# A change to a kernel

A Trainium2 kernel in Tile. Each change is traced through the code before it is run; then its result is given, and at the end why.

## The inputs

From the reference program:

~~~python
D_MODEL = 1024
BATCH = 1
SEQ = 2048
DEPTH = 2
N_A_LAYERS = DEPTH // 2
N_B_LAYERS = DEPTH - N_A_LAYERS
LRU_WIDTH = D_MODEL * 3 // 2
LRU_BLOCKS = 16
LRU_BLOCK_W = LRU_WIDTH // LRU_BLOCKS
CONV_WIDTH = 4
LRU_C = 8.0
N_Q_HEADS = 16
N_KV_HEADS = 2
GROUP = N_Q_HEADS // N_KV_HEADS
HEAD_DIM = 64
ATT_WIDTH = N_Q_HEADS * HEAD_DIM
WINDOW = 128
BLOCK = 128
EPS = 1e-6
kernel_name = "yoco_rglru_swa_sink_alibi_trunk"
_drawn_inputs = setup_inputs
def setup_inputs(seed: int = 0) -> dict:
    key = jax.random.key(seed)
    ks = jax.random.split(key, 20)
    nA, nB, R, D = N_A_LAYERS, N_B_LAYERS, LRU_WIDTH, D_MODEL
    f32 = jnp.float32
    nrm = lambda k, shape, s: jax.random.normal(k, shape, f32) * s
    x = jax.random.normal(ks[0], (BATCH, SEQ, D), f32)
    a_norm_g = 1.0 + nrm(ks[1], (nA, D), 0.02)
    a_w_in = nrm(ks[2], (nA, D, 2 * R), D ** -0.5)
    a_conv_w = nrm(ks[3], (nA, CONV_WIDTH, R), CONV_WIDTH ** -0.5)
    a_conv_b = nrm(ks[4], (nA, R), 0.01)
    a_gate_r_w = nrm(ks[5], (nA, LRU_BLOCKS, LRU_BLOCK_W, LRU_BLOCK_W), LRU_BLOCK_W ** -0.5)
    a_gate_r_b = nrm(ks[6], (nA, R), 0.01)
    a_gate_i_w = nrm(ks[7], (nA, LRU_BLOCKS, LRU_BLOCK_W, LRU_BLOCK_W), LRU_BLOCK_W ** -0.5)
    a_gate_i_b = nrm(ks[8], (nA, R), 0.01)
    a8 = jax.random.uniform(ks[9], (nA, R), f32, 0.9, 0.999)
    a0 = a8 ** (1.0 / LRU_C)
    a_lambda = jnp.log(a0) - jnp.log1p(-a0)
    a_w_out = nrm(ks[10], (nA, R, D), R ** -0.5)
    kv_norm_g = 1.0 + nrm(ks[11], (D,), 0.02)
    w_kv = nrm(ks[12], (D, 2 * N_KV_HEADS * HEAD_DIM), D ** -0.5)
    k_norm_g = 1.0 + nrm(ks[13], (HEAD_DIM,), 0.02)
    b_norm_g = 1.0 + nrm(ks[14], (nB, D), 0.02)
    b_w_in = nrm(ks[15], (nB, D, 2 * ATT_WIDTH), D ** -0.5)
    q_norm_g = 1.0 + nrm(ks[16], (nB, HEAD_DIM), 0.02)
    sinks = nrm(ks[17], (nB, N_Q_HEADS), 0.5)
    b_w_out = nrm(ks[18], (nB, ATT_WIDTH, D), ATT_WIDTH ** -0.5)
    return {"x": x, "a_norm_g": a_norm_g, "a_w_in": a_w_in, "a_conv_w": a_conv_w,
            "a_conv_b": a_conv_b, "a_gate_r_w": a_gate_r_w, "a_gate_r_b": a_gate_r_b,
            "a_gate_i_w": a_gate_i_w, "a_gate_i_b": a_gate_i_b, "a_lambda": a_lambda,
            "a_w_out": a_w_out, "kv_norm_g": kv_norm_g, "w_kv": w_kv, "k_norm_g": k_norm_g,
            "b_norm_g": b_norm_g, "b_w_in": b_w_in, "q_norm_g": q_norm_g, "sinks": sinks,
            "b_w_out": b_w_out}
def setup_inputs(seed=0):
    import zlib
    import numpy as np
    out = dict(_drawn_inputs(seed))
    spreads = {}
    factors = {'a_norm_g': 5.232,
     'a_gate_r_b': 8.0,
     'a_gate_i_b': 8.0,
     'kv_norm_g': 8.0,
     'k_norm_g': 8.0,
     'b_norm_g': 8.0,
     'q_norm_g': 8.0,
     'sinks': 64.0}
    for name, (base, spread) in spreads.items():
        noise = np.random.default_rng([zlib.crc32(name.encode()), seed]).standard_normal(out[name].shape)
        drawn = base * np.exp(spread * noise) if base else spread * noise
        out[name] = __import__('jax').numpy.asarray(drawn.astype(out[name].dtype))
    for name, factor in factors.items():
        out[name] = (out[name] * factor).astype(out[name].dtype)
    return out
~~~

## The kernel

This version passes the check below. Parts that the changes do not touch are left out, as marked.

~~~python
import itertools
import math
from contextlib import ExitStack
import numpy as np
import concourse.bass as bass
import concourse.tile as tile
from concourse import mybir
from concourse.masks import make_identity
from concourse._compat import with_exitstack
F32 = mybir.dt.float32
F16 = mybir.dt.float16
BF16 = mybir.dt.bfloat16
I32 = mybir.dt.int32
U32 = mybir.dt.uint32
AF = mybir.ActivationFunctionType
ALU = mybir.AluOpType
AX = mybir.AxisListType
P = 128
S = 2048
D = 1024
R = 1536
NB = S // P
KD = D // P
KR = R // P
CH = 512
NCH = S // CH
NTRI = 4
HEADS = 16
HD = 64
EPS = 1e-6
GCOLS = 480
NEG = -3.0e38
LEAD = 25852
PAIR, GAPS = 440, (1000, 800)
TIMES = ((3400, 2618, 5141, 853), (3000, 7453, 7241, 5986), (0, 3400, 8541, 853), (0, 853, 853, 7653))
RANK = (4, 4, 0, 1, 0, 5, 1, 5, 4, 1, 3, 3, 5, 1)
RATE = (3, 3, 3, 2)
LATE = (0, 0, 0, 300, -100, 200)
F2AHEAD = 200
LO_POOL = (1, 2)
AHEAD = (200, 200, 200)
X_RING = (0, 1, 4)
HL_RING = (2, 3, 5)
LN2_15 = 15.0 * math.log(2.0)
ACT_, DVE_, POOL_, SP_ = range(4)
WAKE = 60
class Flag:
    def __init__(self, plan):
        self.plan, self.t, self.queue = plan, None, []
    def set(self):
        self.t = self.plan.now
        for chain, rank in self.queue:
            self.plan.step(chain, rank, self.t)
class Plan:
    def __init__(self):
        self.now = 0.0
        self.free = [0.0] * 4
        self.port = [0.0] * 4
        self.table = None
        self.asks = []
        self.n = 0
    def go(self, chain, rank):
        self.step(chain, rank, self.now + WAKE)
    def step(self, chain, rank, t):
        now, self.now = self.now, t
        r = next(chain, None)
        while r is not None and not isinstance(r, Flag) and r[0] is None:
            self.n += 1
            self.asks.append((t + r[1], rank, self.n, chain, (None, 0)))
            self.now = now
            return
        if isinstance(r, Flag):
            if r.t is None:
                r.queue.append((chain, rank))
            else:
                self.n += 1
# ... lines 77 to 81 left out
    def begin(self, ask):
        t, rank, n, chain, r = ask
        e = r[0]
        if e is None:
            return t
        t = max(t, self.free[e])
        if len(r) > 2 and r[2]:
            t = max(t, self.port[DVE_ + POOL_ - e])
        if len(r) > 3 and self.table not in (None, r[3]):
            t += 1280
        return t
# ... lines 93 to 123 left out
        assert all(h is None for h in heads), "the plan is stuck"
@with_exitstack
def trunk(ctx, tc, x, wA, gw, par, gains, woA, wkv, wB, woB, vec, alib, out):
    nc = tc.nc
    act, dve, pool, pe = nc.scalar, nc.vector, nc.gpsimd, nc.tensor
    cp = ctx.enter_context(tc.tile_pool(name="cp", bufs=1))
    wp = ctx.enter_context(tc.tile_pool(name="wp", bufs=1))
    xk = ctx.enter_context(tc.tile_pool(name="xk", bufs=1))
    xpool = ExitStack()
    xp = xpool.enter_context(tc.tile_pool(name="xn", bufs=1))
    tmp = [xp]
    dr = ctx.enter_context(tc.tile_pool(name="dr", bufs=1, space=bass.MemoryType.DRAM))
    psA = ExitStack()
    tpb = [2]
    psum = [psA.enter_context(tc.tile_pool(name="psA", bufs=1, space=bass.MemoryType.PSUM))]
    id16 = xp.tile([P, P], F16, name="id16")
    make_identity(nc, id16)
    id32 = xp.tile([P, P], F32, name="id32")
    make_identity(nc, id32)
    ones = cp.tile([P, P], F32, name="ones")
    dve.memset(ones, 1.0)
    mhalf = cp.tile([P, HEADS], F32, name="mhalf")
    dve.memset(mhalf, -0.5)
    gain = xp.tile([P, 3 * KD], F32, name="gain")
    nc.scalar.dma_start(gain, gains)
    gabs = xp.tile([P, 3 * KD], F32, name="gabs")
    dve.scalar_tensor_tensor(gabs, gain, -1.0, gain, ALU.mult, ALU.max)
    pr = xp.tile([P, KR, 8], F32, name="pr")
    yD = dr.tile([NB, P, KR, P], F32, name="yD")
    x1D = dr.tile([NB, P, D], F32, name="x1D")
    def pst(shape, dt, tag, name, bufs):
        return psum[0].tile(shape, dt, tag=tag, name=name, bufs=bufs)
    cnt = [0]
    def uniq(s):
        cnt[0] += 1
        return f"{s}_{cnt[0]}"
    def f2_turn(mx, n):
        tp = pst([n, P], F32, "tp", uniq("f2t"), 2)
        pe.transpose(tp, mx, id32)
        return tp
    def f2_round(tp, n):
        m1 = xp.tile([n, 1], F32, tag="f2m", name=uniq("f2m"), bufs=2)
        dve.tensor_reduce(m1, tp, AX.X, ALU.max)
        m2 = xp.tile([n, 1], F32, tag="f2n", name=uniq("f2n"), bufs=2)
        dve.tensor_scalar(m2, m1, 1e-30, None, ALU.max)
        m3 = xp.tile([n, 1], F32, tag="f2o", name=uniq("f2o"), bufs=2)
        dve.tensor_scalar(m3.bitcast(U32), m2.bitcast(U32), 0x7F800000, None, ALU.bitwise_and)
        dg = xp.tile([n, n], F32, tag="f2d", name=uniq("f2d"), bufs=2)
        dve.tensor_scalar(dg, id32[:n, :n], m3, None, ALU.mult)
        return dg
    def f2_back(dg, n):
        bp = pst([P, n], F32, "tp", uniq("f2b"), 2)
        pe.matmul(bp, ones[:n, :], dg, start=True, stop=True)
        return bp
    def floor2(mx, n, keep):
        with tc.high_priority(offset=F2AHEAD):
            dve.tensor_copy(keep, f2_back(f2_round(f2_turn(mx, n), n), n))
    def floor2_apart(mx, n, keep, t1, t2):
        for _ in range(t1):
            yield 1
        with tc.issue_after(lastmm[0].ins):
            tp = f2_turn(mx, n)
        yield 1
        dg = f2_round(tp, n)
        for _ in range(t2):
            yield 1
        with tc.issue_after(lastmm[0].ins):
            bp = f2_back(dg, n)
        dve.tensor_copy(keep, bp)
    lastmm = [None]
    def col(name, n=1):
        return tmp[0].tile([P, n], F32, tag=f"{name}{n}", name=uniq(name), bufs=2)
    def mm(o, lhsT, rhs, start, stop):
        lastmm[0] = pe.matmul(o, lhsT, rhs, start=start, stop=stop, skip_group_check=True)
    cb2 = xp.tile([P, 2], F32, name="cb2")
    cneg = xp.tile([P, KR], F32, name="cneg")
    chalf = xp.tile([P, KR], F32, name="chalf")
    def conv_bounds():
        cabs = xp.tile([P, KR, 5], F32, name="cabs")
        dve.scalar_tensor_tensor(cabs, pr[:, :, 0:5], -1.0, pr[:, :, 0:5], ALU.mult, ALU.max)
        csum = xp.tile([P, KR], F32, name="csum")
        dve.tensor_reduce(csum, cabs[:, :, 0:4], AX.X, ALU.add)
        cmx = xp.tile([P, 2], F32, name="cmx")
        dve.tensor_reduce(cmx[:, 0:1], csum, AX.X, ALU.max)
        dve.tensor_reduce(cmx[:, 1:2], cabs[:, :, 4], AX.X, ALU.max)
        floor2(cmx, 2, cb2)
    def decay():
        nlam = xp.tile([P, KR], F32, name="nlam")
        lamv = pr[:, :, 7]
        dve.tensor_scalar(nlam, lamv, -1.0, None, ALU.mult)
        nal = xp.tile([P, KR], F32, name="nal")
        dve.tensor_tensor(nal, nlam, lamv, ALU.min)
        ee = xp.tile([P, KR], F32, name="ee")
        act.activation(ee, nal, AF.Exp)
        e2 = xp.tile([P, KR], F32, name="e2")
        dve.tensor_scalar(e2, ee, 2.0, None, ALU.add)
        e3 = xp.tile([P, KR], F32, name="e3")
        dve.reciprocal(e3, e2)
        sv = xp.tile([P, KR], F32, name="sv")
        dve.tensor_tensor(sv, ee, e3, ALU.mult)
        s2 = xp.tile([P, KR], F32, name="s2")
        dve.tensor_tensor(s2, sv, sv, ALU.mult)
        hn = xp.tile([P, KR], F32, name="hn")
# ... lines 227 to 231 left out
        sp = xp.tile([P, KR], F32, name="sp")
# ... lines 233 to 236 left out
    def wtile(name):
        return wp.tile([P, 2, 3072], F16, tag="W", name=name, bufs=4)
    def absmax_rows(src, nk, gcol, dest):
        a = col("amx", nk)
        dve.tensor_reduce(a, src, AX.X, ALU.max, apply_absolute_value=True)
        dve.tensor_tensor(a, a, gabs[:, gcol : gcol + nk], ALU.mult)
        dve.tensor_reduce(dest, a, AX.X, ALU.max)
    def row_scales(nk, gcol, inv):
        gs = col("gs", nk)
        dve.tensor_scalar(gs, gain[:, gcol : gcol + nk], inv, 16384.0, ALU.mult, ALU.mult)
        return gs
    def split_flat(src, scale, hi, lo):
        act.activation(hi, src, AF.Copy, scale=scale)
        dve.scalar_tensor_tensor(lo, src, scale, hi, ALU.mult, ALU.subtract)
    def rstd10(ss, eng):
        var = col("var")
        eng.tensor_scalar(var, ss, 1.0 / D, EPS, ALU.mult, ALU.add)
        rs = col("rs")
        pool.tensor_tensor(rs, var, mhalf[:, 0:1], ALU.pow)
        r10 = col("r10")
        eng.tensor_scalar(r10, rs, 1024.0, None, ALU.mult)
        return r10
    def normalize(xb, hi, lo, rs=pool):
        ss = col("ss")
        act.activation(lo.bitcast(BF16), xb, AF.Square, accum_out=ss)
        split_flat(xb, rstd10(ss, rs), hi, lo)
    def transpose_to(parts, dest):
        for w in range(2):
            tp = pst([P, KD, P], F16, "tp", uniq("xt"), tpb[0])
            for k in range(KD):
                pe.transpose(tp[:, k], parts[w][:, k * P : (k + 1) * P], id16)
            if w == 0:
                act.copy(dest[:, w], tp)
            else:
                dve.tensor_copy(dest[:, w], tp)
    def flip(src, dest):
        nc.sync.dma_start_transpose(dest, src)
    def run_side(side, n, late=0):
        with tc.high_priority(offset=-late):
            for _ in range(n):
                if next(side, None) is None:
                    return
    def drain(g):
        for _ in g or ():
            pass
    PASSES = ((0, 0), (0, 1), (1, 0))
    p1pool = ExitStack()
    p1 = p1pool.enter_context(tc.tile_pool(name="p1", bufs=1, side="right"))
    ymx = xp.tile([P, NCH, KR], F32, name="ymx")
    xnT = [(xk if c > 1 else xp).tile([P, 2 * KD * CH], F16, name=f"xnT{c}") for c in range(NCH)]
    xnV = [t.rearrange("p (w k n) -> p w k n", w=2, k=KD) for t in xnT]
    uhist = xp.tile([P, KR, 3], F32, name="uhist")
    hlast = xp.tile([P, KR], F32, name="hlast")
    def stx(name, shape, dt=F32):
        return p1.tile(shape, dt, tag="st", name=uniq(name), bufs=3)
    def load_x(c, b, dst):
        nc.sync.dma_start(dst, x[c * CH + b * P : c * CH + (b + 1) * P, :])
    def turn_x(c, b, parts):
        transpose_to(parts, xnV[c][:, :, :, b * P : (b + 1) * P])
    def xparts():
        return tuple(p1.tile([P, D], F16, tag=f"ri{w}", name=uniq("xri"), bufs=4) for w in range(2))
    def load_ring(p):
        if p < NB - 4:
            load_x(1 + p // 4, p % 4, xb0[X_RING[p % 3]])
    def norm_chunk(c):
        for b in range(CH // P):
            p = 4 * (c - 1) + b
            if p:
                load_ring(p + 2)
                yield 1
            t = xb0[HL_RING[p % 3]].bitcast(F16)
            normalize(xb0[X_RING[p % 3]], t[:, 0:D], t[:, D : 2 * D])
            flip(t, xnV[c].rearrange("p w k n -> p (w k) n")[:, :, b * P : (b + 1) * P])
            yield 1
    def load_part(g, part, h, t):
        c0 = part * R + g * 384
        nc.sync.dma_start(t, wA[:, c0 : c0 + 384].rearrange("(k p) c -> p k c", p=P)[:, 4 * h : 4 * h + 4])
    def part_loads(g, part):
        st = [stx("st", [P, 4, 384]) for _ in range(2)]
        for h in range(2):
            load_part(g, part, h, st[h])
        return st
    def part_max(st, m):
        mx = col("mx", 2)
        for h in range(2):
            absmax_rows(st[h], 4, 4 * h, mx[:, h : h + 1])
            yield 1
        dve.tensor_reduce(m, mx, AX.X, ALU.max)
    def split_part(part, W, st, pw):
        inv = col("inv")
        dve.reciprocal(inv, pw)
        gs = row_scales(KD, 0, inv)
        w = wtile(uniq("w")).rearrange("p a (k c) -> p a k c", k=KD)
        W["w%d" % part], W["p%d" % part] = w, pw
        for k in range(KD):
            split_flat(st[k // 4][:, k % 4], gs[:, k : k + 1], w[:, 0, k], w[:, 1, k])
            if k % 2:
                yield 1
    def gates_load(g):
        st = stx("gst", [P, 2 * GCOLS])
        nc.sync.dma_start(st, gw[g])
        return st
    def split_gates(W, st, pw):
        inv = col("inv")
        dve.reciprocal(inv, pw)
        sc = col("gsc")
        dve.tensor_scalar(sc, inv, 16384.0, None, ALU.mult)
        w = p1.tile([P, 2, 2, GCOLS], F16, tag="gw", name=uniq("gw"), bufs=2)
        for i in range(2):
            split_flat(st[:, i * GCOLS : (i + 1) * GCOLS], sc, w[:, 0, i], w[:, 1, i])
            yield 1
        W["gt"], W["pg"] = w, pw
    def scales_x(g, W):
# ... lines 350 to 362 left out
        cw = xp.tile([P, 3, 5], F32, tag="cwS", name=uniq("cwS"), bufs=2)
# ... lines 364 to 368 left out
    def scales_g(W):
        rsc = col("rsc")
        dve.tensor_scalar(rsc, W["pb"], W["pg"], 2.0**-28, ALU.mult, ALU.mult)
        gsc = col("gsc2")
        dve.tensor_scalar(gsc, W["p1"], 2.0**-24, None, ALU.mult)
        W["rsc"], W["gsc"] = rsc, gsc
    def prep(g, W):
# ... lines 376 to 395 left out
        scales_g(W)
    def proj(w, j, c, name):
        o = pst([P, CH], F32, "mm", name, 6)
        n = 0
        for wi, xi in PASSES:
            for k in range(KD):
                mm(o, w[:, wi, k, j * P : (j + 1) * P], xnV[c][:, xi, k, :], n == 0, n == 3 * KD - 1)
                n += 1
        return o
# ... lines 405 to 420 left out
    def unit(g, c, W):
        xs, hls, gss = [], [], []
        b3 = p1.tile([P, 2, CH], F16, tag="b3", name=uniq("b3"), bufs=2)
        def inx(j):
            t = 3 * g + j
            o = first[j] if first else proj(W["w0"], j, c, uniq("pu"))
            with tc.high_priority(offset=AHEAD[0]):
                u = p1.tile([P, CH + 3], F32, tag="u", name=uniq("u"), bufs=3)
# ... lines 429 to 435 left out
                xc = p1.tile([P, CH], F32, tag="xc", name=uniq("xc"), bufs=4)
# ... lines 437 to 440 left out
                hl = p1.tile([P, 2, CH], F16, tag="hl", name=uniq("hl"), bufs=4)
# ... lines 442 to 447 left out
        def ing(j):
            o = proj(W["w1"], j, c, uniq("pg"))
            with tc.high_priority(offset=AHEAD[1]):
                gs = p1.tile([P, CH], F32, tag="gs", name=uniq("gs"), bufs=4)
                act.activation(gs, o, AF.Silu, scale=W["gsc"])
            gss.append(gs)
        def gate(w):
# ... lines 455 to 464 left out
            for j in range(3):
                t = 3 * g + j
                v = p1.tile([P, CH], F32, tag=f"ri{w}", name=uniq("ri"), bufs=4)
# ... lines 468 to 471 left out
        def decayed(ra):
            qs = []
            for j in range(3):
                t = 3 * g + j
                q = p1.tile([P, CH], F32, tag="q", name=uniq("q"), bufs=3)
# ... lines 477 to 484 left out
        def recur(j, a, i, q):
            t = 3 * g + j
            dve.scalar_tensor_tensor(i, xs[j], W["isig"], i, ALU.mult, ALU.mult)
            dve.scalar_tensor_tensor(q, a, 1.0, q, ALU.add, ALU.mult)
            dve.tensor_tensor(i, i, q, ALU.mult)
            h = p1.tile([P, CH], F32, tag="h", name=uniq("h"), bufs=2)
            init = 0.0 if c == 0 else hlast[:, t : t + 1]
            dve.tensor_tensor_scan(h, a, i, init, ALU.mult, ALU.add)
            if c + 1 < NCH:
                pool.tensor_copy(hlast[:, t : t + 1], h[:, CH - 1 : CH])
            return h
        def emit_y(j, h):
            t = 3 * g + j
            gs = gss[j]
            dve.tensor_tensor(gs, h, gs, ALU.mult)
            dve.tensor_reduce(ymx[:, c, t : t + 1], gs, AX.X, ALU.max, apply_absolute_value=True)
            pool.dma_start(
                yD[4 * c : 4 * c + 4, :, t, :].rearrange("b p n -> p b n"),
                gs.rearrange("p (b n) -> p b n", n=P),
            )
# ... lines 505 to 546 left out
    def first_side():
        m = col("m", 2)
        yield from part_max(st0[2:4], m[:, 0:1])
        dve.tensor_reduce(m[:, 1:2], g0, AX.X, ALU.max, apply_absolute_value=True)
        pw = col("pw1", 2)
        floor2(m, 2, pw)
        yield from split_part(1, W0, st0[2:4], pw[:, 0:1])
        load_ring(2)
        yield from split_gates(W0, g0, pw[:, 1:2])
        decay()
        scales_g(W0)
    def ahead(loads, n):
        q, loads = [], list(loads)
        for _ in range(len(loads)):
            while len(q) <= n and loads:
                q.append(loads.pop(0)())
            yield q.pop(0)
    def wo_load(k):
        st = stx("wst", [P, D])
        nc.sync.dma_start(st, woA[k * P : (k + 1) * P, :])
        return st
    def wo_tiles():
        return ahead([lambda k=k: wo_load(k) for k in range(KR)], 2)
    def w_out_scale():
        omx = xp.tile([P, KR], F32, name="omx")
        tiles = wo_tiles()
# ... lines 573 to 582 left out
        iwo = xp.tile([P, 1], F32, name="iwo")
# ... lines 584 to 586 left out
    def w_out_prep(q):
        w = wtile(uniq("wo")).rearrange("p a (k c) -> p a k c", k=3)
        wo.append(w)
        for k in range(3):
            st = next(wos)
            yield 1
            split_flat(st, swo, w[:, 0, k], w[:, 1, k])
    def y_scales(c0, c1):
        n = c1 - c0
        ym = col("ym", n)
        dve.tensor_reduce(ym, ymx[:, c0:c1], AX.X, ALU.max)
        yield from floor2_apart(ym, n, py[:, c0:c1], 4, 6)
        iy = col("iy", n)
        dve.reciprocal(iy, py[:, c0:c1])
        dve.tensor_scalar(sy[:, c0:c1], iy, 16384.0, None, ALU.mult)
        if c1 == NCH:
            dve.tensor_scalar(cA[:, c0:c1], py[:, c0:c1], pwo, 2.0**-28, ALU.mult, ALU.mult)
    pwo = xp.tile([P, 1], F32, name="pwo")
    swo = xp.tile([P, 1], F32, name="swo")
    py, sy, cA = (xp.tile([P, NCH], F32, name=n) for n in ("py", "sy", "cA"))
    W = W0
    for g in range(NTRI):
# ... lines 609 to 633 left out
        W = Wn
# ... lines 635 to 637 left out
    bw = ctx.enter_context(tc.tile_pool(name="bw", bufs=1, side="right", reuse_waits="tile"))
    wq = [bw.tile([P, 2, 2, 2 * D], F16, name=f"wq{i}") for i in range(4)]
    wk = bw.tile([P, 2, KD, 256], F16, name="wk")
    vecs = bw.tile([P, 144], F32, name="vecs")
    xT = [bw.tile([P, 2 * KD, P], F16, name=f"xT{i}") for i in range(2)]
    nc.sync.dma_start(vecs, vec)
    pBs = bw.tile([P, 4], F32, name="pBs")
    pB = {k: pBs[:, i : i + 1] for i, k in enumerate(("kv", "q", "g", "o"))}
    swb = bw.tile([P, 1], F32, name="swb")
# ... lines 647 to 654 left out
        yh = [xnT[b % 2][:, h0 + i * KR * P : h0 + (i + 1) * KR * P] for i in range(2)]
# ... lines 656 to 675 left out
    def bstage():
        stg[0] += 1
        i = stg[0] % 4
        return xnT[3].bitcast(F32)[:, i * D : (i + 1) * D]
    def load_kv(i):
        st = bstage().rearrange("p (k c) -> p k c", k=4)
        nc.sync.dma_start(st, wkv.rearrange("(k p) c -> p k c", p=P)[:, 4 * i : 4 * i + 4])
        return st
    def load_row(w, k, c0):
        st = bstage()
        nc.sync.dma_start(st, w[k * P : (k + 1) * P, c0 : c0 + D])
        return st
# ... lines 688 to 690 left out
    def prep_B():
        mx = col("bmx", 2)
        m4 = col("m", 4)
        mq = xp.tile([P, 3, KD], F32, name="mq")
# ... lines 695 to 704 left out
        tiles = ahead(kv_loads + wB_loads, 3)
# ... lines 706 to 715 left out
        gsb = [xp.tile([P, KD], F32, name=f"gsb{h}") for h in range(2)]
# ... lines 717 to 731 left out
    ws = wspool.enter_context(tc.tile_pool(name="ws", bufs=1))
    def orow(wi, k):
        i = 2 * (k % 4) + wi
        return xnT[2 + k // 4][:, i * D : (i + 1) * D]
    def ws_load(k):
        st = ws.tile([P, D], F32, tag="ws", name=uniq("ws"), bufs=2)
        nc.sync.dma_start(st, woB[k * P : (k + 1) * P, :])
        return st
    def prep_out():
        for k, st in enumerate(ahead([lambda k=k: ws_load(k) for k in range(KD)], 1)):
            yield 1
            split_flat(st, swb, orow(0, k), orow(1, k))
            yield 1
    side = itertools.chain(y_scales(2, NCH), prep_B(), prep_out())
    for b in range(NB):
        for _ in out_block(b):
            run_side(side, 2 if b else 0, LATE[5])
        if b == NB - 3:
            drain(side)
            fx = ws.tile([P, D], F32, tag="ws", name="fx", bufs=2)
            nc.sync.dma_start(fx, x1D[0])
            fh = ws.tile([P, D], F32, tag="ws", name="fh", bufs=2).bitcast(F16)
            normalize(fx, fh[:, 0:D], fh[:, D : 2 * D])
            flip(fh, xT[0])
    wspool.close()
    xpool.close()
    psA.close()
    psum[0] = ctx.enter_context(tc.tile_pool(name="psB", bufs=1, space=bass.MemoryType.PSUM, reuse_waits="tile"))
    p3 = ctx.enter_context(tc.tile_pool(name="p3", bufs=1, reuse_waits="tile"))
    tmp[0] = p3
    wA_, wB_, wC_, ppx = (wtile(n).rearrange("p a b -> p (a b)") for n in ("sq", "qy", "gg", "ppx"))
    sS = wA_[:, 0 : 4 * D].bitcast(F32).rearrange("p (h n) -> p h n", h=HEADS)
    qnS = wA_[:, 4 * D : 6 * D].bitcast(F32).rearrange("p (h d) -> p h d", h=HEADS)
    qhS = wB_[:, 0 : 2 * D].rearrange("p (h r d) -> p h r d", h=HEADS, r=2)
    yS = wB_[:, 2 * D : 4 * D].bitcast(F32)
    yhl = wB_[:, 4 * D : 6 * D]
    dummy = p3.tile([P, 2 * 512], F16, name="dummy")
    pool.memset(dummy, 0.0)
    gsS = [wC_[:, 2 * i * D : 2 * (i + 1) * D].bitcast(F32) for i in range(2)]
    ph1 = p3.tile([P, 2 * D], F16, name="ph1")
    phS = [t.rearrange("p (w h n) -> p w h n", w=2, h=8) for t in (wC_[:, 4 * D : 6 * D], ph1)]
    xhl = ppx[:, 0 : 2 * D]
    pTs = [ppx[:, 2 * n * D : 2 * (n + 1) * D].rearrange("p (w h n) -> p w h n", w=2, h=8) for n in (1, 2)]
    gg = p3.tile([P, HD], F32, name="gg")
    dve.scalar_tensor_tensor(gg, vecs[:, 0:64], 0.125, vecs[:, 64:128], ALU.mult, ALU.mult)
    ggm = p3.tile([P, 1], F32, name="ggm")
    dve.tensor_reduce(ggm, gg, AX.X, ALU.max, apply_absolute_value=True)
    dve.tensor_scalar(ggm, ggm, 2.0**-20, None, ALU.max)
    pgg = p3.tile([P, 1], F32, name="pgg")
    dve.tensor_scalar(pgg.bitcast(U32), ggm.bitcast(U32), 0x7F800000, None, ALU.bitwise_and)
    igg = p3.tile([P, 1], F32, name="igg")
    dve.reciprocal(igg, pgg)
    gk = p3.tile([P, HD], F32, name="gk")
    dve.tensor_scalar(gk, gg, igg, 2048.0, ALU.mult, ALU.mult)
    qsc = p3.tile([P, HEADS], F32, name="qsc")
    ssc = p3.tile([P, HEADS], F32, name="ssc")
    for h in range(0, HEADS, 2):
        pool.memset(qsc[:, h : h + 2], 2.0 ** (4 + h // 2))
        pool.memset(ssc[:, h : h + 2], 2.0 ** -(15 + h // 2))
    dve.tensor_scalar(ssc, ssc, pgg, None, ALU.mult)
    iss = p3.tile([P, 1], F32, name="iss")
    dve.tensor_scalar(iss, igg, 2.0**15, None, ALU.mult)
    al = p3.tile([P, 2 * P], F32, name="al")
    nc.sync.dma_start(al, alib)
    dve.tensor_scalar(al, al, iss, None, ALU.mult)
    negt = p3.tile([P, P], F32, name="negt")
    pool.affine_select(negt, ones, [[1, P]], ALU.is_gt, 0.0, base=0, channel_multiplier=-1)
    mask = p3.tile([P, P], I32, name="mask")
    dve.tensor_copy(mask, negt)
    dve.tensor_scalar(negt, negt, NEG, None, ALU.mult)
    def eps_of(key, name):
        i = p3.tile([P, 1], F32, name=name + "i")
        dve.reciprocal(i, pB[key])
        e = p3.tile([P, 1], F32, name=name)
        dve.tensor_scalar(i, i, 2.0**24, None, ALU.mult)
        dve.tensor_tensor(e, i, i, ALU.mult)
        dve.tensor_scalar(e, e, EPS, None, ALU.mult)
        return e
    epsk = eps_of("kv", "epsk")
    epsq = eps_of("q", "epsq")
    gscB = p3.tile([P, 1], F32, name="gscB")
    dve.tensor_scalar(gscB, pB["g"], 2.0**-24, None, ALU.mult)
    cB = p3.tile([P, 1], F32, name="cB")
    dve.tensor_scalar(cB, pB["o"], pB["kv"], 2.0**-31, ALU.mult, ALU.mult)
    st = [dict() for _ in range(NB)]
    bsf = lambda n: slice(8 * n, 8 * n + 8)
    flag = lambda: Flag(plan)
    plan = Plan()
    F = {k: [flag() for _ in range(NB)] for k in ("x1", "xT", "kT", "vt", "qT", "gs", "yT", "yfree", "q", "proj", "out")}
    H = {k: [flag() for _ in range(2 * NB)] for k in ("s", "cut", "pT", "pU", "sums", "gsr", "pv")}
    ring = {"mm": [], "s": [], "po": []}
    def slot(kind, bufs):
        r = ring[kind]
        return [r[-bufs]] if len(r) >= bufs else []
    def taken(kind):
        ring[kind].append(flag())
        return ring[kind][-1]
    def proj3(o, xt, w, n0, n1, nk=KD):
        d = 4 * (n1 - n0) / 2.4
        i = 0
        for xi, wi in PASSES:
            for k in range(nk):
                if i and i % 4 == 0:
                    yield [], d
                mm(o[0], xt[:, xi * nk + k, :], w(wi, k)[:, n0:n1], i == 0, i == 3 * nk - 1)
                i += 1
    def product(need, shape, xt, w, n0, n1, nk, then):
        yield need + slot("mm", 3), 4 * (n1 - n0) / 2.4
        o = [pst(shape, F32, "mm", uniq("pm"), 3)]
        free = taken("mm")
        yield from proj3(o, xt, w, n0, n1, nk)
        then(o[0], free)
    def qrow(wi, k):
        return wq[k // 2][:, wi, k % 2, :]
    def kvrow(wi, k):
        return wk[:, wi, k, :]
    def project(b):
        xt = xT[b % 2]
        yield from product([F["xT"][b]], [P, 256], xt, kvrow, 0, 256, KD, lambda o, f: plan.go(kv_chain(b, o, f), RANK[3]))
        st[b]["qparts"] = [flag() for _ in range(2)]
        for n in range(2):
            yield from product(
                [], [P, CH], xt, qrow, n * CH, n * CH + CH, KD, lambda o, f, n=n: plan.go(q_part(b, n, o, f), RANK[4])
            )
        plan.go(q_chain(b), RANK[5])
    def project_gate(b):
        xt = xT[b % 2]
        st[b]["gs"] = gsS[b % 2]
        st[b]["gparts"] = [flag() for _ in range(2)]
        for n in range(2):
            yield from product(
                [],
                [P, CH],
                xt,
                qrow,
                D + n * CH,
                D + n * CH + CH,
                KD,
                lambda o, f, n=n: plan.go(g_part(b, n, o, f), RANK[6]),
            )
        F["proj"][b].set()
    def finish(b):
        d = st[b]
        parts = d["parts"]
        nk = KD // parts
        for p in range(parts):
            for n in range(2):
                yt = d["yTt"][:, 2 * p * nk : 2 * (p + 1) * nk]
                yield from product(
                    [],
                    [P, CH],
                    yt,
                    lambda wi, k: orow(wi, p * nk + k),
                    n * CH,
                    n * CH + CH,
                    nk,
                    lambda o, f, n=n, p=p: plan.go(x_add(b, n, p, o, f), RANK[7]),
                )
            if p + 1 < parts:
                yield [d["yTp"]], 0
        F["out"][b].set()
    def scores(b, n):
        d = st[b]
        yield [F["qT"][b], F["kT"][b]], 0
        if n == 0:
            for k in ("rl", "lsum", "mr", "mt", "bi", "sk"):
                d[k] = col(k, HEADS)
            d["parts"] = 2 if b == NB - 1 else 1
        qT, kt = d["qT"], d["kT"]
        left = [4]
        for hp in range(4 * n, 4 * n + 4):
            yield slot("s", 3), PAIR
            o = pst([P, 2, 2 * P], F32, "s", uniq("s"), 3)
            free = taken("s")
            for i in range(2):
                h = 2 * hp + i
                for w in range(2):
                    mm(o[:, i], qT[:, h], kt[:, h // 8, w].rearrange("p r n -> p (r n)"), w == 0, w == 1)
            plan.go(evacuate(b, n, hp, o, free, left), RANK[0])
            yield GAPS[0]
        H["s"][2 * b + n].set()
    def values(b, n):
        d = st[b]
        i = 2 * b + n
        yield [F["vt"][b], H["pT"][i]], 0
        plan.go(scale_gate(b, n), RANK[1])
        vt = d["vt"]
        for q4 in range(2):
            for k, p in enumerate((pTs[n], phS[n])):
                yield (slot("po", 2) if k == 0 else [H["pU"][i]]), 300
                if k == 0:
                    o = pst([P, 4, 2, HD], F32, "po", uniq("po"), 2)
                    free = taken("po")
                for w in range(2):
                    for j in range(4):
                        h = 4 * q4 + j
                        of = o[:, j, 0] if w else o[:, j].rearrange("p a d -> p (a d)")
                        v = vt[:, k, n, 0] if w else vt[:, k, n].rearrange("p a d -> p (a d)")
                        mm(of, p[:, w, h], v, k + w + j == 0, k == 1 and w == 1)
            plan.go(y_part(b, n, q4, o, free), RANK[2])
            if q4 == 0:
                yield GAPS[1]
        H["pv"][i].set()
    def attention():
        for b in range(NB):
            g = TIMES[min(b, 1) if b < NB - 2 else b - NB + 4]
            yield from scores(b, 0)
            yield g[0]
            if b:
                yield from values(b - 1, 1)
            yield g[1]
            yield from scores(b, 1)
            yield g[2]
            yield from values(b, 0)
            yield g[3]
        yield from values(NB - 1, 1)
    def others():
        yield from project(0)
        yield from project_gate(0)
        for b in range(NB):
            if b + 1 < NB:
                yield from project(b + 1)
                yield from project_gate(b + 1)
            if b:
                yield [F["yT"][b - 1]], 0
                yield from finish(b - 1)
        yield [F["yT"][NB - 1]], 0
        yield from finish(NB - 1)
    def products():
        debt = 0.0
        fill = others()
        head = next(fill)
        for item in itertools.chain([LEAD], attention(), [1e9]):
            if isinstance(item, tuple):
                yield item
                continue
            debt += item
            while debt > 0 and head is not None:
                yield head
                debt -= head[1]
                head = next(fill, None)
    def fetch_chain(b):
        if b >= 4:
            yield st[b - 4]["stored"]
        yield SP_, 300
        xb = p3.tile([P, D], F32, tag="x1", name=uniq("x1"), bufs=4)
        nc.sync.dma_start(xb, x1D[b])
        st[b]["x1"] = xb
        yield None, 3300
        F["x1"][b].set()
    def norm_chain():
        for b in range(1, NB):
            yield F["x1"][b]
            xb = st[b]["x1"]
            hi, lo = xhl[:, 0:D], xhl[:, D : 2 * D]
            yield ACT_, 1250
# ... lines 988 to 993 left out
            rs = col("rs")
            pool.tensor_tensor(rs, var, mhalf[:, 0:1], ALU.pow)
            yield DVE_, 160, 1
            r10 = col("r10")
# ... lines 998 to 1008 left out
    def kv_chain(b, kv, free):
        d = st[b]
        yield ACT_, 650
        kn = p3.tile([P, 2, HD], F32, tag="kn", name=uniq("kn"), bufs=1)
# ... lines 1013 to 1016 left out
        kva = col("kva", 2)
        dve.tensor_scalar(kva, kss, 1.0 / HD, epsk, ALU.mult, ALU.add)
        yield POOL_, 720
        rk = col("rk", 2)
        pool.tensor_tensor(rk, kva, mhalf[:, 0:2], ALU.pow)
        yield DVE_, 500
        for h in range(2):
            dve.scalar_tensor_tensor(kn[:, h], kv[:, h * 64 : h * 64 + 64], rk[:, h : h + 1], gk, ALU.mult, ALU.mult)
        yield ACT_, 270
        v32 = p3.tile([P, 2, HD], F32, tag="v32", name=uniq("v32"), bufs=2)
        act.activation(v32, kv[:, 128:256].rearrange("p (h d) -> p h d", h=2), AF.Copy, scale=2.0**-21)
        d["v32"] = v32
        free.set()
        plan.go(v_chain(b), RANK[10])
        yield ACT_, 500
        kd = p3.tile([P, 2, 2, 2, HD], F16, tag="kd", name=uniq("kd"), bufs=1)
# ... lines 1033 to 1035 left out
        for r in range(2):
            pool.tensor_tensor(kd[:, :, 1, r], kn, kd[:, :, 0, 0], ALU.subtract)
        if b >= 2:
            yield H["s"][2 * b - 3]
        yield SP_, 1200
        kt = p3.tile([P, 2, 2, 2, P], F16, tag="kT", name=uniq("kT"), bufs=2)
        flip(kd.rearrange("p h w r d -> p (h w r d)"), kt.rearrange("p h w r n -> p (h w) r n")[:, :, 1, :])
        d["kT"] = kt
        yield None, 1700
        yield POOL_, 620, 1
        if b == 0:
            pool.memset(kt[:, :, :, 0, :], 0.0)
        else:
            pool.tensor_copy(kt[:, :, :, 0, :], st[b - 1]["kT"][:, :, :, 1, :])
        F["kT"][b].set()
    def v_chain(b):
        d = st[b]
        v32 = d["v32"]
        if b >= 3:
            yield H["pv"][2 * b - 5]
        yield ACT_, 280
        vt = p3.tile([P, 2, 2, 2, HD], F16, tag="vt", name=uniq("vt"), bufs=3)
        act.copy(vt[:, 0, :, 0], v32)
        yield POOL_, 880, 1
        vd = p3.tile([P, 2, HD], F32, tag="vd", name=uniq("vd"), bufs=1)
        pool.tensor_tensor(vt[:, 0, :, 1], v32, vt[:, 0, :, 0], ALU.subtract)
        if b == 0:
            pool.tensor_scalar(vd, v32, -1.0, None, ALU.mult)
        else:
            pool.tensor_tensor(vd, st[b - 1]["v32"], v32, ALU.subtract)
        yield ACT_, 290
        act.copy(vt[:, 1, :, 0], vd)
        yield POOL_, 430, 1
        pool.tensor_tensor(vt[:, 1, :, 1], vd, vt[:, 1, :, 0], ALU.subtract)
        d["vt"] = vt
        F["vt"][b].set()
    def q_part(b, n, o, free):
        if b:
            yield F["q"][b - 1]
        sq = qhS.rearrange("p h r d -> p (h r d)").bitcast(F32)
        sl = qnS[:, 8 * n : 8 * n + 8].rearrange("p h d -> p (h d)")
        yield ACT_, 1170
        act.activation(sq[:, n * CH : n * CH + CH], o, AF.Square)
        act.copy(sl, o)
        free.set()
        st[b]["qparts"][n].set()
    def q_chain(b):
        d = st[b]
# ... lines 1084 to 1088 left out
        qss = col("qss", HEADS)
        dve.tensor_reduce(qss, sq.rearrange("p (h d) -> p h d", d=HD), AX.X, ALU.add)
        yield DVE_, 230, 1
        qva = col("qva", HEADS)
        dve.tensor_scalar(qva, qss, 1.0 / HD, epsq, ALU.mult, ALU.add)
        yield POOL_, 2920
        rq = col("rq", HEADS)
        pool.tensor_tensor(rq, qva, mhalf, ALU.pow)
        yield POOL_, 220, 1
        rq2 = col("rq2", HEADS)
        pool.tensor_tensor(rq2, rq, qsc, ALU.mult)
        yield POOL_, 1900, 1
        pool.tensor_tensor(qn, qn, rq2.unsqueeze(2).to_broadcast([P, HEADS, HD]), ALU.mult)
        yield ACT_, 1050
        act.copy(qh[:, :, 0], qn)
# ... lines 1104 to 1108 left out
        qT = p3.tile([P, HEADS, P], F16, tag="qT", name=uniq("qT"), bufs=1)
        flip(qh.rearrange("p h r d -> p (h r d)"), qT)
        F["q"][b].set()
        d["qT"] = qT
        yield None, 2900
        F["qT"][b].set()
    def g_part(b, n, o, free):
        if b >= 2:
            yield F["yfree"][b - 2]
        yield ACT_, 690, 0, "silu"
        act.activation(st[b]["gs"][:, n * CH : n * CH + CH], o, AF.Silu, scale=gscB)
        free.set()
        st[b]["gparts"][n].set()
    def evacuate(b, n, hp, o, free, left):
        s, d = sS, st[b]
        sl = s[:, 2 * hp : 2 * hp + 2]
        if b and hp % 4 == 0:
            yield H["cut"][2 * b + n - 2]
        yield ACT_, 350
        act.copy(sl, o[:, :, P:])
        yield DVE_, 440
        dve.copy_predicated(sl, mask.unsqueeze(1).to_broadcast([P, 2, P]), o[:, :, 0:P])
        free.set()
        if b == 0:
            yield DVE_, 330, 1
            dve.tensor_tensor(sl, sl, negt.unsqueeze(1).to_broadcast([P, 2, P]), ALU.add)
        yield DVE_, 440, 1
        for i in range(2):
            h = 2 * hp + i
            m = d["mr"][:, h : h + 1]
            dve.tensor_tensor_reduce(s[:, h], s[:, h], al[:, i * P : (i + 1) * P], 1.0, -3.4e38, ALU.add, ALU.max, m)
        left[0] -= 1
        if left[0] == 0:
            plan.go(softmax(b, n), RANK[11])
    def softmax(b, n):
        s, d = sS, st[b]
# ... lines 1145 to 1151 left out
        for h in range(8 * n, 8 * n + 8):
# ... lines 1153 to 1160 left out
            )
        plan.go(row_sums(b, n), RANK[12])
        ph, pT = phS[n], pTs[n]
        if b:
            yield H["pv"][i - 2]
        yield DVE_, 700, 1
        dve.tensor_copy(ph[:, 0], s[:, hs])
        yield DVE_, 1220, 1
        dve.tensor_tensor(ph[:, 1], s[:, hs], ph[:, 0], ALU.subtract)
        H["cut"][i].set()
        yield SP_, 1900
        flip(ph.rearrange("p w h n -> p (w h n)"), pT.rearrange("p w h n -> p (w h) n"))
        yield None, 2500
        H["pT"][i].set()
        for w in range(2):
            yield POOL_, 1090, 1
            pool.affine_select(ph[:, w], pT[:, w], [[0, 8], [-1, P]], ALU.is_gt, 0.0, base=0, channel_multiplier=1)
        H["pU"][i].set()
    def row_sums(b, n):
        d = st[b]
# ... lines 1181 to 1189 left out
        dve.reciprocal(rl, lsum)
        H["sums"][i].set()
    def scale_gate(b, n):
        d = st[b]
        hs = bsf(n)
        yield H["sums"][2 * b + n]
        yield d["gparts"][n]
        gv = d["gs"].rearrange("p (h d) -> p h d", d=HD)
        yield POOL_, 1050, 1
        pool.tensor_tensor(gv[:, hs], gv[:, hs], d["rl"][:, hs].unsqueeze(2).to_broadcast([P, 8, HD]), ALU.mult)
        H["gsr"][2 * b + n].set()
    def y_part(b, n, q4, o, free):
        if b and n == 0 and q4 == 0:
            yield F["yfree"][b - 1]
        c0 = n * CH + q4 * 256
        yv = yS[:, c0 : c0 + 256].rearrange("p (h d) -> p h d", d=HD)
        yield ACT_, 370
        act.copy(yv, o[:, :, 1])
        yield DVE_, 420
        dve.tensor_tensor(yv, yv, o[:, :, 0], ALU.add)
        free.set()
        if q4 == 1 and (n == 1 or st[b]["parts"] == 2):
            plan.go(gate_chain(b, n if st[b]["parts"] == 2 else 0), RANK[13])
    def gate_chain(b, i):
        d = st[b]
        parts = d["parts"]
        n = D // parts
        y, gs = yS, d["gs"]
        yield H["gsr"][2 * b + (i if parts == 2 else 0)]
        yield H["gsr"][2 * b + (i if parts == 2 else 1)]
        yi = y[:, i * n : (i + 1) * n]
        yield DVE_, 1225 / parts, 1
        dve.tensor_tensor(yi, yi, gs[:, i * n : (i + 1) * n], ALU.mult)
        yield DVE_, 1220 / parts
        ya = col("ya")
# ... lines 1225 to 1227 left out
        pyb = col("pyb")
        dve.tensor_scalar(pyb.bitcast(U32), ya.bitcast(U32), 0x7F800000, None, ALU.bitwise_and)
        iyb = col("iyb")
        dve.reciprocal(iyb, pyb)
        syb = col("syb")
        dve.tensor_scalar(syb, iyb, 16384.0, None, ALU.mult)
        co = col("co")
        dve.tensor_tensor(co, pyb, cB, ALU.mult)
        d.setdefault("co", []).append(co)
        yh = yhl[:, 2 * i * n : 2 * (i + 1) * n]
        yield ACT_, 1150 / parts
        act.activation(yh[:, 0:n], yi, AF.Copy, scale=syb)
        yield DVE_, 1285 / parts, 1
        dve.scalar_tensor_tensor(yh[:, n : 2 * n], yi, syb, yh[:, 0:n], ALU.mult, ALU.subtract)
        if i == parts - 1:
            F["yfree"][b].set()
        if b and i == 0:
            yield F["out"][b - 1]
        yield SP_, 1900
        if i == 0:
            d["yTt"] = p3.tile([P, 2 * KD, P], F16, tag="yT", name=uniq("yT"), bufs=1)
            d["yTp"] = flag()
        m = 2 * KD // parts
        flip(yh, d["yTt"][:, i * m : (i + 1) * m])
        yield None, 2700
        (F["yT"][b] if i == 0 else d["yTp"]).set()
    def x_add(b, n, p, o, free):
        d = st[b]
        sl = d["x1"][:, n * CH : n * CH + CH]
        yield DVE_, 740
        dve.scalar_tensor_tensor(sl, o, d["co"][p], sl, ALU.mult, ALU.add)
        free.set()
        if d["parts"] == 2:
            if p == 1:
                yield SP_, 300
                nc.sync.dma_start(out[b * P : (b + 1) * P, n * CH : n * CH + CH], sl)
        elif n == 1:
            yield POOL_, 640
            pool.dma_start(out[b * P : (b + 1) * P, :], d["x1"])
            yield None, 3300
            d["stored"].set()
    for b in range(NB):
        st[b]["stored"] = flag()
    F["xT"][0].set()
    first = len(nc.cur_bb.bb.instructions)
    for b in range(NB):
        plan.go(fetch_chain(b), RANK[8])
    plan.go(norm_chain(), RANK[9])
    plan.run([products()])
    last = {}
    for ins in list(nc.cur_bb.bb.instructions)[first:]:
        if ins.engine in last:
            dep = mybir.DependencyInfo(mybir.DependencyClass.NoSync, mybir.DependencyReason.DATA)
            tc.add_manual_dep(ins, last[ins.engine], dep, reason="plan")
        last[ins.engine] = ins.name
_OUTS = [((S, D), "float32")]
def _layout(inputs):
# ... lines 1285 to 1287 left out
    for g in range(NTRI):
        for i, w in enumerate((wr, wi)):
            b = w[4 * g : 4 * g + 4]
            o = gw[g, :, i]
# ... lines 1292 to 1329 left out
def kernel(**inputs):
# ... lines 1331 to 1334 left out
    for name, a in _layout(inputs).items():
        a = np.ascontiguousarray(a)
        arrays[f"in_{name}_dram"] = a
        args.append(
            nc.dram_tensor(f"in_{name}_dram", a.shape, mybir.dt.from_np(a.dtype), kind="ExternalInput").ap()
        )
    for i, (shape, dtype) in enumerate(_OUTS):
        dt = mybir.dt.from_np(np.dtype(dtype))
        args.append(nc.dram_tensor(f"out_{i}_dram", shape, dt, kind="ExternalOutput").ap())
# ... lines 1344 to 1348 left out
~~~

## The check

Each version is built for the chip and then run in the instruction-level simulator with its race detector on. The run must end, and the outputs must be finite and agree with the reference within bounds. A version can fail by a data race, a semaphore race, a deadlock, NaN or inf, wrong values, a read of memory that it has not written, or a refusal by the build. The simulator fills memory that was never written with NaN and refuses most reads of bytes that still belong to an earlier tile. Tile gives a tile its slot at its first write; tiles of one tag take their slots in the order in which the code first writes them, while other ready work may be reordered; a deadlock over slots is found when the kernel is built.

## Change 1, to the kernel above

~~~diff
--- before.py
+++ after.py
@@ -30,10 +30,11 @@
 EPS = 1e-6
 GCOLS = 480
 NEG = -3.0e38
-LEAD = 25852
+LEAD = 29258
 PAIR, GAPS = 440, (1000, 800)
-TIMES = ((3400, 2618, 5141, 853), (3000, 7453, 7241, 5986), (0, 3400, 8541, 853), (0, 853, 853, 7653))
-RANK = (4, 4, 0, 1, 0, 5, 1, 5, 4, 1, 3, 3, 5, 1)
+TIMES = ((0, 8541, 0, 0), (3000, 8306, 8935, 3439), (0, 0, 853, 3400), (0, 0, 8518, 3400))
+LATER = (1, 0, 2)
+RANK = (4, 5, 2, 1, 4, 4, 0, 5, 2, 2, 5, 4, 5, 4)
 RATE = (3, 3, 3, 2)
 LATE = (0, 0, 0, 300, -100, 200)
 F2AHEAD = 200
@@ -765,8 +766,6 @@
     qhS = wB_[:, 0 : 2 * D].rearrange("p (h r d) -> p h r d", h=HEADS, r=2)
     yS = wB_[:, 2 * D : 4 * D].bitcast(F32)
     yhl = wB_[:, 4 * D : 6 * D]
-    dummy = p3.tile([P, 2 * 512], F16, name="dummy")
-    pool.memset(dummy, 0.0)
     gsS = [wC_[:, 2 * i * D : 2 * (i + 1) * D].bitcast(F32) for i in range(2)]
     ph1 = p3.tile([P, 2 * D], F16, name="ph1")
     phS = [t.rearrange("p (w h n) -> p w h n", w=2, h=8) for t in (wC_[:, 4 * D : 6 * D], ph1)]
@@ -935,28 +934,27 @@
     def attention():
         for b in range(NB):
             g = TIMES[min(b, 1) if b < NB - 2 else b - NB + 4]
-            yield from scores(b, 0)
-            yield g[0]
+            steps = [scores(b, 0), scores(b, 1), values(b, 0)]
             if b:
-                yield from values(b - 1, 1)
-            yield g[1]
-            yield from scores(b, 1)
-            yield g[2]
-            yield from values(b, 0)
-            yield g[3]
+                steps.insert(1 if b < NB - 1 else 2, values(b - 1, 1))
+            for step, more in zip(steps, g):
+                yield from step
+                yield more
         yield from values(NB - 1, 1)
     def others():
-        yield from project(0)
-        yield from project_gate(0)
+        seq = [("project", 0), ("gate", 0)]
         for b in range(NB):
             if b + 1 < NB:
-                yield from project(b + 1)
-                yield from project_gate(b + 1)
+                seq += [("project", b + 1), ("gate", b + 1)]
             if b:
-                yield [F["yT"][b - 1]], 0
-                yield from finish(b - 1)
-        yield [F["yT"][NB - 1]], 0
-        yield from finish(NB - 1)
+                seq.append(("finish", b - 1))
+        for i, late in reversed(list(enumerate(LATER))):
+            j = seq.index(("finish", NB - 1 - len(LATER) + i))
+            seq.insert(j + late, seq.pop(j))
+        for kind, b in seq + [("finish", NB - 1)]:
+            if kind == "finish":
+                yield [F["yT"][b]], 0
+            yield from {"project": project, "gate": project_gate, "finish": finish}[kind](b)
     def products():
         debt = 0.0
         fill = others()
@@ -1051,10 +1049,10 @@
     def v_chain(b):
         d = st[b]
         v32 = d["v32"]
-        if b >= 3:
-            yield H["pv"][2 * b - 5]
+        if b >= 2:
+            yield H["pv"][2 * b - 3]
         yield ACT_, 280
-        vt = p3.tile([P, 2, 2, 2, HD], F16, tag="vt", name=uniq("vt"), bufs=3)
+        vt = p3.tile([P, 2, 2, 2, HD], F16, tag="vt", name=uniq("vt"), bufs=2)
         act.copy(vt[:, 0, :, 0], v32)
         yield POOL_, 880, 1
         vd = p3.tile([P, 2, HD], F32, tag="vd", name=uniq("vd"), bufs=1)
@@ -1241,11 +1239,11 @@
         dve.scalar_tensor_tensor(yh[:, n : 2 * n], yi, syb, yh[:, 0:n], ALU.mult, ALU.subtract)
         if i == parts - 1:
             F["yfree"][b].set()
-        if b and i == 0:
-            yield F["out"][b - 1]
+        if b >= 2 and i == 0:
+            yield F["out"][b - 2]
         yield SP_, 1900
         if i == 0:
-            d["yTt"] = p3.tile([P, 2 * KD, P], F16, tag="yT", name=uniq("yT"), bufs=1)
+            d["yTt"] = p3.tile([P, 2 * KD, P], F16, tag="yT", name=uniq("yT"), bufs=2)
             d["yTp"] = flag()
         m = 2 * KD // parts
         flip(yh, d["yTt"][:, i * m : (i + 1) * m])
~~~

### Trace

1. The hunks in order.
- Constants: `LEAD` 29258, new `TIMES`, `LATER`, new `RANK`. These steer only the emission order made by `Plan`.
- `dummy` (2 KiB per partition) and its Pool memset go. No printed line reads it.
- `attention()`: a `steps` list zipped with the gaps. Block 15 becomes s(15,0), s(15,1), v(14,1), v(15,0), then v(15,1).
- `others()`: the list `seq`, with `LATER` moving finish 12, 13, 14.
- `v_chain`: tag `vt` from 3 to 2 slots, wait on `H["pv"][2b-3]`.
- `gate_chain`: tag `yT` from 1 to 2 slots, wait on `F["out"][b-2]`.

2. Space. `vt` is 2*2*2*64*2 = 1024 bytes, one slot fewer. `yT` is 16*128*2 = 4096 bytes, one more. `dummy` was 2048. Net growth is 1024 bytes. The pool total cannot be formed from the printed lines, and the growth is small.

3. Does `vt(b)` overwrite a live tile? It takes the slot of `vt(b-2)`, read by v(b-2,0) and v(b-2,1). The flag `H["pv"][2b-3]` is index 2(b-2)+1, set after the last matmul of v(b-2,1). For b=2 that is pv[1], for b=15 pv[27]. The count closes.

4. Does `yT(b)` overwrite a live tile? It takes the slot of `yT(b-2)`, read by `finish(b-2)`, and `yield F["out"][b - 2]` follows those matmuls. Block 15 uses one tile for both parts and waits on out[13]. The shared `yhl` is rewritten by block b after `yfree[b-1]`, which is set before the flip of b-1. That flip now waits on the older out[b-3], so it is emitted no later than under the former wait.

5. `seq` at the end. It starts as P14 G14 F12 P15 G15 F13 F14. i=2 pops F14 and inserts past the end, so it stays last. i=1 moves nothing. i=0 puts F12 one place later: P14 G14 P15 F12 G15 F13 F14, then F15. No index is lost.

6. Filler costs: kv 6*427 and q 12*853 give P = 12800; G = 10240; F = 10240. A middle block is 33280. Debt of a middle block: 8*1000 + 2*800 + 3000+8306+8935+3439 = 33280. Block 0 has three steps, so the fourth gap is dropped: 8000+800+8541 = 17341. Thus 29258+17341 = 46599, which is 519 past the start of P2 (46080). Block b begins 519 into P(b+1), up to block 13.

7. `v32` has 2 slots, and `v_chain(b-1)` reads `st[b-2]["v32"]`. Could `kv_chain(b)` write `v32(b)` before that read, now that `v_chain` waits longer? In the middle, P(b) follows F(b-3), whose `yT` needs v(b-3,1), exactly what `v_chain(b-1)` awaits. P15 lost that cover, since F12 follows it. By debt, v(12,1) comes 7000 into block 13 and P15 begins 22521 into it, so the read comes first by about 15 µs.

8. `kT`: `kv_chain(15)` waits on `H["s"][27]`, s(13,1), complete 20106 into block 13, before P15. The copy in `kv_chain(14)` from `kT(13)` belongs to P14, far earlier.

9. Block 15 order. `softmax(15,1)` waits on pv[29], v(14,1), which no longer precedes s(15,1). v(14,1) needs only pT[29] and pU[29], from `softmax(14,1)`, which awaits pv[27]. No cycle is there. `y_part(15,0,0)` waits on yfree[14], after v(14,1), which still precedes v(15,0).

10. `evacuate` waits on `cut` only for `hp % 4 == 0`. Could hp=5 of s(15,1) overwrite `sS` before `softmax(14,1)` copies it? Between the two score groups stand v(14,0), gaps of 853, 800 and 3400, and s(15,0) at 4*1440: over 12 µs. The exponential lines of `softmax` and the picker in `run` are left out, so this margin stays unproven either way.

11. `co`: `col("co")` has 2 slots, and block 15 makes two of them since `parts` is 2. Sequence: co(13), co(14), co(15,0), co(15,1). co(15,1) needs one of the slots of co(14) and co(15,0). co(15,0) is read by `x_add` of finish 15. co(14) is read by both `x_add(14, n)`. Which is emitted first, `x_add(14,1)` or co(15,1)?

12. Filler positions counted from P14: G14 to 23040, P15 35840, F12 46080, G15 56320, F13 66560, F14 76800. Block 14 starts at 519+33280 = 33799; its debt is 8000+1600+853+3400 = 13853, giving 47652. Block 15 adds 8000+1600+8518+3400 = 21518, giving 69170 when v(15,1) starts. Its own gap of 800 gives 69970. F14 then has about 6830 ns left: two groups for n=0, then all six of n=1. `x_add(14,1)` comes near 6.9 µs after v(15,1).

13. co(15,1): `y_part(15,1,1)` costs ACT 370 and DVE 420, then `gate_chain(15,1)` costs DVE 612 and 610: about 2 to 2.6 µs after v(15,1). Its other wait, gsr[31], is a Pool job of 1050 started with v(15,1); even behind the two `affine_select` jobs it ends about when the last product does. F14 cannot be hurried, as 1e9 only issues it back to back.

14. Check of the same count on the old constants: 25852+20812 = 46664, so block 14 began 584 into P15. Block 14 added 22394 and block 15 added 18959, giving 41937 of 43520 at v(15,1). After the 800 gap at most one group of F14 remained, so `x_add(14,1)` came ahead of co(15,1). The old count agrees with a version that passes; the new one turns the order round.

15. co(13) against co(15,0): F13 has at most one group left after v(15,0), so `x_add(13,1)` is asked at about 0.9 µs at the latest, against 1.4 µs or more for co(15,0). Tight, but in order.

16. Consequence of step 12. The write `dve.tensor_tensor(co, pyb, cB, ALU.mult)` for co(15,1) stands on DVE ahead of `x_add(14,1)`. The closing loop with `tc.add_manual_dep(ins, last[ins.engine], ...)` fixes that order. The write needs a slot; co(14) is released only after `x_add(14,1)`, and co(15,0) only after `x_add` of block 15. Both come later on the same engine. That is a cycle over slots, and the build finds it. No flag in `gate_chain` waits for out[14].

17. Weighing. The slot waits for `vt` and `yT` close exactly. The `sS` margin is only possible trouble. The `co` order rests on printed costs with about 4 µs of difference, though `run` and three lines of `gate_chain` are unseen. The forecast is a deadlock found at build. Should it pass, the riskiest access would be this co(15,1), closed only by an emission of `x_add(14,1)` earlier than counted.

Verdict before the run: it deadlocks (chance of passing: 35 in 100).

### Result

The version deadlocked.

~~~text
DeadlockException: Deadlock detected!
Tile co_1767_14644 (needed by I-14645, InstTensorTensor from kernel.py::1233) is waiting for a slot of tag 'co1' of pool 'p3' (bufs=2); all of that tag's slots are held by co_1748_14457, co_1758_14561.
If the tiles on a line above must be live at the same time, raise bufs= for their tag or give some of them another tag.
  line 1342, in kernel: with tile.TileContext(nc) as tc:
~~~

## Trying a fix

Step 16 found this: `co_1767_14644` is co(15,1), written by I-14645 at line 1233, and the holders `co_1748_14457` and `co_1758_14561` are co(14) and co(15,0). Tag `co1` has bufs=2; a third slot supplies the room without delaying `gate_chain` for `F["out"][14]`.

~~~diff
--- before.py
+++ after.py
@@ -1230,5 +1230,5 @@
         syb = col("syb")
         dve.tensor_scalar(syb, iyb, 16384.0, None, ALU.mult)
-        co = col("co")
+        co = p3.tile([P, 1], F32, tag="co1", name=uniq("co"), bufs=3)
         dve.tensor_tensor(co, pyb, cB, ALU.mult)
         d.setdefault("co", []).append(co)
~~~

With three slots co(15,1) takes that of co(13), last read by `x_add(13,1)`, about one block before; co(15,0) takes that of co(12), which removes the tight case of step 15 too. The added slot holds 4 bytes per partition before padding, so the space total should hold. Remaining risk: the `sS` margin of step 10, since `evacuate` waits on `cut` only for `hp % 4 == 0`, and left-out lines that may hide a second deadlock. Chance of passing: 83 in 100.

The patched version produced NaN or inf.

~~~text
NonfiniteError: qy_7464 has 1 nonfinite elements, 0.0003814697265625%
~~~

### A second try, on top of the first

The co slots now suffice: the deadlock is gone, and a fault it hid shows. One element of `qy` is 1/262144, so the checked view is 128 by 2048 F16, likely `yhl` whole, as `flip(yh, ...)` reads it when `parts` is 1. Only `y_part(b,0,0)` waits on `yfree[b-1]`; `y_part(b,0,1)` is a separate chain that overwrites `yS[:, 256:512]` without waiting. New `TIMES` leave 4000+853 between v(13,1) and v(14,0), against 21241 in a middle block, while `gate_chain(13)` costs at least 4880 by the printed lines after its `y_part`, before queueing. Values changed between the row maximum behind `syb` and the scaled copy can overflow F16. Both `n == 0` parts need the flag; `n == 1` is held through the `po` ring. `evacuate` has the same slip at `hp % 4 == 0`.

~~~diff
--- before.py
+++ after.py
@@ -1121,5 +1121,5 @@
         s, d = sS, st[b]
         sl = s[:, 2 * hp : 2 * hp + 2]
-        if b and hp % 4 == 0:
+        if b:
             yield H["cut"][2 * b + n - 2]
         yield ACT_, 350
@@ -1198,5 +1198,5 @@
         H["gsr"][2 * b + n].set()
     def y_part(b, n, q4, o, free):
-        if b and n == 0 and q4 == 0:
+        if b and n == 0:
             yield F["yfree"][b - 1]
         c0 = n * CH + q4 * 256
~~~

Every write of block b into `yS` is now emitted after the last read by `gate_chain(b-1)`, and every score pair after `cut` of the same half. No cycle arises: `yfree[b-1]` and `cut` rest on products emitted earlier, and the first chain of each set already waits on them. No space is added. The extra waits can shift the planned order slightly, and left-out lines of `q_chain` or `softmax` may hold another missing wait. Chance of passing: 77 in 100.

The patched version passed the check.

The patched version passed in the simulator; it was not run on a chip. The patch cures both faults and keeps the whole change. It gives up a third `co1` slot and some freedom in emitting `y_part(b,0,1)` and the later score pairs. The two waits were run together, so the `cut` hunk is not proven. The row maximum behind `syb` was guessed at from left-out lines. The size in the message does not single out `yhl`: `qhS` is also 128 by 2048 F16 in the same tile, and only the passing run speaks for `yS`. The 4000+853 counts only the filler between v(13,1) and v(14,0): the score products add 4*440, and `y_part(14,0,1)` comes a further 2000 after v(14,0) starts, so the planned costs alone do not show that it overtakes `gate_chain(13)`. "about one block before" is false: `x_add(13,1)` comes only some µs before co(15,1). The write into `yhl` against `flip` of block b-1 still has no flag.

## Why change 1 failed

The first fault is the one in step 16. The rule, slots held until the tile's last access (here the read in `x_add`), fits the message and the code. The original kernel had the same two slots and no flag here either: its `TIMES` left at most one group of F14, so `x_add(14,1)` came first. A third slot removed the deadlock, with the new constants kept.

The second fault, which the build had hidden, is most likely one of emission order. Tile keeps conflicting accesses to a tile in the order in which the code emits them. A write emitted before an older block's last read is therefore no race to it, and the read gets the new values. A flag has to hold every chain that writes the shared range, directly or through another wait, unless the planned order is known to hold. The old `TIMES` left 3400+4000+8541 = 15941 between v(13,1) and v(14,0), and 18694 in a middle block, but only 853+4000+853 = 5706 between v(14,1) and v(15,0), and that version passed. The shorter gap in block 14 is therefore not a full explanation. `RANK` changed too, for `gate_chain` from 1 to 4 and for `y_part` from 0 to 2, and the picker in `run` is left out. No message names the block or the write; the run with both new waits passed.

On a chip. The build stops while the instructions are being ordered, so no program exists and nothing reaches a chip.

The trace in hindsight. The forecast was right. Steps 11 to 16 decided it, and the recount gives their numbers.

Step 9 is false in "v(14,1) needs only pT[29] and pU[29]": `values` also waits on `F["vt"][14]` and on `slot("po", 2)`. The conclusion stands. The same step names the `yfree` wait of `y_part(15,0,0)` and passes over `y_part(15,0,1)`, which had none. Step 17 took co(15,1) for the riskiest access even should the build pass; the second run shows another fault behind it, which no step looked for in `yS`.

Steps 10 and 13 lean on the unseen `run` and on left-out lines. Step 4's "no later than under the former wait" is argued from one wait, while `RANK` and `TIMES` changed too. The patched version closes the `sS` doubt of step 10 with `if b:` before the `cut` wait, though no run shows that it was needed. The `yhl` order of step 4 still rests on planned times.

To carry over. When a change moves planned work or lets a later block start sooner, count for each small tag how many tiles live between write and last read, in the last block too where it makes two, and compare the emission order of the new write with the freeing read. Do the same for each shared range that several chains write: check that every one of them waits on the flag, itself or through another wait, and where only a gap in the plan keeps the order, count that gap anew with each change.
